# Transformer encoder layer with two local attention branches and gated projections

A Trainium2 kernel in Tile, and a series of changes to it. Each change is traced through the code, then its result is given.

The kernel splits each fp32 operand into a rounded high part and a remainder, so that several TensorE products rebuild the precision, and it forms the up projection and the input projection of blocks 0 and 1 from seven block products each. Windowed attention (`attn_a`) and attention on a grid 64 columns wide (`attn_b`) run as generators that `drive` keeps two deep, while `paced` places the remaining projection steps of `fill` behind recorded matmuls. Queries, keys, values, gates and block results pass through DRAM tiles between the phases. On-chip pools are opened and closed on the left and right sides, and a tile of a later pool waits until the earlier tiles in its bytes are released. PSUM is one set of eight banks, under the tags `mm`, `s`, `pt` and `av` from the attention phase to the output projection, and as `pm0` to `pm7` after it.

## The inputs

The reference program's inputs, by name, type and shape:

~~~text
x: float32 [1, 2048, 1024]
norm_mix: float32 [1, 1024]
w_in: float32 [1, 1024, 4352]
b_gate: float32 [1, 2048]
sink: float32 [1, 8]
rpb: float32 [1, 8, 15, 31]
w_proj_a: float32 [1, 512, 1024]
w_proj_b: float32 [1, 512, 1024]
w_out: float32 [1, 1024, 1024]
norm_mlp: float32 [1, 1024]
w_up: float32 [1, 1024, 4096]
w_down: float32 [1, 4096, 1024]
norm_final: float32 [1024]
~~~

## The kernel

This version passes the check below. Parts that the changes do not touch are left out, as marked.

~~~python
from contextlib import ExitStack, nullcontext
import concourse.bass as bass
import concourse.tile as tile
from concourse import mybir
from concourse.masks import make_identity
from concourse._compat import with_exitstack
F32 = mybir.dt.float32
F32R = mybir.dt.float32r
AF = mybir.ActivationFunctionType
ALU = mybir.AluOpType
PSUM = bass.MemoryType.PSUM
DRAM = bass.MemoryType.DRAM
D = 1024
S = 2048
HD = 64
AH = 8
BH = 8
FF = 4096
EPS = 1e-6
P = 128
KC = D // P
NB = 4
BT = 512
ROWS = 32
GW = 64
NEG = -1.0e30
O_QA, O_KA, O_VA, O_QB, O_KB, O_VB, O_GA, O_GB = 0, 512, 640, 768, 1280, 1792, 2304, 3328
B_R0 = [0, 4, 12, 20]
B_NR = [12, 16, 16, 12]
B_C0 = [0, 8, 24, 40]
B_W = [24, 32, 32, 24]
B_USE = [(0, 1), (0, 2), (0, 2), (1, 2), (1, 2), (2, 2), (2, 2), (3, 1)]
T_ROWS = 26
T_RO = 12
T_COFF = [8, 8, 8, 15]
T_W = [24, 32, 32, 24]
JT = [0, 1, 1, 2]
IT = [0, 1, 1, 2]
def bias_layout():
    off, at = {}, 0
    start = []
    for j in (0, 1, 3):
        start.append(at)
        for i in (0, 1, 3):
            off[(JT[j], IT[i])] = at - start[-1]
            at += B_NR[i] * B_W[j]
        start.append(at)
    return off, start, at
# ... lines 49 to 74 left out
def encoder_layer(ctx, tc, x, norm_mix, w_in, b_gate, sink, rpb, w_pa, w_pb, w_out,
                  norm_mlp, w_up, w_down, norm_final, dist_a, mask_b, out):
    nc = tc.nc
    V, A, G, PE, SY = nc.vector, nc.scalar, nc.gpsimd, nc.tensor, nc.sync
    def pool(name, side=None, space=None, stack=None):
        kw = {"reuse_waits": "tile"} if space is not DRAM else {}
        if side:
            kw["side"] = side
        if space:
            kw["space"] = space
        return (stack or ctx).enter_context(tc.tile_pool(name=name, bufs=1, **kw))
    def pools(stack, side, tags, name):
        return {t: pool(f"{name}_{t}", side=side, stack=stack) for t in tags}
    cp = pool("cp", side="left")
# ... lines 89 to 91 left out
    def psum(tag, bufs):
        n_ps[0] += 1
        return pps[tag].tile([P, 512], F32, tag=tag, bufs=bufs, name=f"{tag}_{n_ps[0]}")
    n_t = [0]
    def T(pl, shape, dt, tag, bufs):
        n_t[0] += 1
        pl = pl[tag] if isinstance(pl, dict) else pl
        return pl.tile(shape, dt, tag=tag, bufs=bufs, name=f"{tag}_{n_t[0]}")
    ident = cp.tile([P, P], F32, name="ident")
    make_identity(nc, ident)
    g_mix = cp.tile([P, KC], F32, name="g_mix")
    g_mlp = cp.tile([P, KC], F32, name="g_mlp")
    bg = cp.tile([P, 16], F32, name="bg")
    sink_t = cp.tile([P, AH], F32, name="sink_t")
    power = cp.tile([P, 1], F32, name="power")
    G.memset(power, -0.5)
    warm = cp.tile([P, 1], F32, name="warm")
    G.memset(warm, 1.0)
    A.activation(warm, warm, AF.Square)
    def flipped(t):
        (step, n), _ = t.ap
        return bass.AP(t.tensor, t.offset + P - 1, [[step, n], [P, 4], [-16, 8], [-1, 16]])
    def bcast(ap1d, n):
        return bass.AP(ap1d.tensor, ap1d.offset, [[0, P], [1, n]])
    qs_a = [[dp.tile([P, 8, 4, P], F32, name=f"qs_a{g}{m}") for m in range(2)] for g in range(2)]
    ks_a = [dp.tile([2, P, S // 2], F32, name=f"ks_a{m}") for m in range(2)]
    vs_a = [dp.tile([2, P, 8, P], F32, name=f"vs_a{m}") for m in range(2)]
    qs_b = [dp.tile([2, P, 4, 4, P], F32, name=f"qs_b{t}") for t in range(4)]
    ks_b = [dp.tile([2, P, S], F32, name=f"ks_b{t}") for t in range(4)]
    vs_b = [dp.tile([4 * GW, 4, 512], F32, name=f"vs_b{t}") for t in range(4)]
    h1d = [dp.tile([D, BT], F32, name=f"h1d{b}") for b in range(2)]
    zg = [[dp.tile([2, D, BT], F32, name=f"zg{b}")] for b in range(NB)]
    y_a = [dp.tile([256, S], F32, name=f"y_a{g}") for g in range(2)]
    y_b = [dp.tile([P, S], F32, name=f"y_b{t}") for t in range(4)]
    x2d = [dp.tile([BT, D], F32, name=f"x2d{b}") for b in range(NB)]
    tabs = [dp.tile([BH, T_ROWS * w], F32, name=f"tab{n}") for n, w in enumerate((24, 32, 24))]
    pending = []
    def put(dst, src):
        pending.append((dst, src))
    def flush(keep=0):
        while len(pending) > keep:
            A.dma_start(*pending.pop(0))
    def split_weights(raw, hl):
        A.copy(hl[:, 0], raw)
        G.tensor_tensor(out=hl[:, 1], in0=raw, in1=hl[:, 0].bitcast(F32), op=ALU.subtract)
    def slice_of(parts):
        raw = T(wp, [P, KC, P], F32, "raw", 3)
        at = 0
        for ap, n in parts:
            SY.dma_start(raw[:, at : at + n, :], ap.rearrange("(k p) f -> p k f", p=P))
            at += n
        hl = T(wp, [P, 2, KC, P], F32R, "whl", 2)
        split_weights(raw, hl)
        return hl
    def cols(w, c, n=P):
        return w[:, c : c + n]
    def mm3(ps, lh, ll, rh, rl, first, last):
        PE.matmul(ps, lh, rh, start=first, stop=False)
        PE.matmul(ps, lh, rl, start=False, stop=False)
        PE.matmul(ps, ll, rh, start=False, stop=last)
    def feature_tile(ps, hl, pages):
        hi, lo = pages
        for k in range(KC):
            mm3(ps, hl[:, 0, k, :], hl[:, 1, k, :], hi[k // 4][:, k % 4, :], lo[k // 4][:, k % 4, :],
                k == 0, k == KC - 1)
    last_dma = [None]
    def load_tile(pl, tag, bufs, rows):
        t = T(pl, [P, D], F32, tag, bufs)
        last_dma[0] = SY.dma_start(t, rows).ins
        return t
    def rstd_of(pl, t, jp=None):
        st = T(pl, [P, 4], F32, "st", 4)
        junk = T(pl if jp is None else jp, [P, 512], F32, "junk", 1)
        for n in range(2):
            A.activation(junk, t[:, n * 512 : (n + 1) * 512], AF.Square, accum_out=st[:, n : n + 1])
        r = st[:, 2 : 3]
        V.scalar_tensor_tensor(out=r, in0=st[:, 0:1], scalar=D * EPS, in1=st[:, 1:2], op0=ALU.add, op1=ALU.add)
        G.tensor_tensor(out=r, in0=r, in1=power, op=ALU.pow)
        return r
    def normalised(pl, tiles, jp=None):
        for t in tiles:
            V.tensor_scalar(t, t, rstd_of(pl, t, jp), float(D) ** 0.5, ALU.mult, ALU.mult)
    def turned(ps, tiles, k):
        for t in range(4):
            PE.transpose(ps[:, t * P : (t + 1) * P], tiles[t][:, k * P : (k + 1) * P], ident)
    def add(eng, out, a, b, op=ALU.add):
        return eng.tensor_tensor(out=out, in0=a, in1=b, op=op).ins
    def split(src, hi, lo, eng):
        A.copy(hi, src)
        eng.tensor_tensor(out=lo, in0=src, in1=hi.bitcast(F32), op=ALU.subtract)
    def mm3s(ps, lh, ll, rh, rl, first, last):
        PE.matmul(ps, lh, rh, start=first, stop=False, skip_group_check=True)
        PE.matmul(ps, lh, rl, start=False, stop=False, skip_group_check=True)
        PE.matmul(ps, ll, rh, start=False, stop=last, skip_group_check=True)
    def halves(t):
        return t[:, 0:2], t[:, 2:4]
    def ring(stack, tag, shape, dt, bufs, side="right"):
        pl = pool(f"r_{tag}", side=side, stack=stack)
        return lambda: T(pl, shape, dt, tag, bufs)
    PAGE = [P, 4, BT]
# ... lines 192 to 199 left out
    def zbank(pl, bufs=1):
        n_ps[0] += 1
        return pl.tile([P, 512], F32, tag="b", bufs=bufs, name=f"zb_{n_ps[0]}")
# ... lines 203 to 214 left out
    kvw = ring(s_kv, "kvw", [P, 4, 256], F32, 2)
    xp.update(pools(s_kv, "right", ("junk", "st"), "x0"))
    class Junk(dict):
        def __missing__(self, tag):
            return self
        def tile(self, *a, **k):
            return in_e()[:, 0]
    def x_tiles(pl, b, bufs):
        out = []
        for t in range(4):
            xt = T(pl, [P, D], F32, "xin", bufs)
            r = b * BT + t * P
            last_dma[0] = SY.dma_start(xt, xf[r : r + P]).ins
            out.append(xt)
        return out
    ORDER = (1, 2, 5, 6, 7, 4, 3)
    def in_weights(c, w):
        return [row_half(c, w, p) for p in range(2)]
    def in_left(ws, w):
        a11, a21 = ws[0][:, :, 0:w], ws[0][:, :, w : 2 * w]
        a12, a22 = ws[1][:, :, 0:w], ws[1][:, :, w : 2 * w]
        def parts(src, eng):
            hl = in_whl()[:, :, :, 0:w]
            split(src, hl[:, 0], hl[:, 1], eng)
            return hl
        s1, s2 = None, None
        for n in ORDER:
# ... lines 242 to 250 left out
            yield parts({1: a11, 2: a12, 5: s1, 6: s2, 7: a21, 4: a22, 3: a12}[n], G if n in (4, 3) else V)
    def v_parts(col, b, vt, p2, v2):
        for t in range(4):
            PE.transpose(p2[:, t * P : (t + 1) * P], vt[:, t * P : (t + 1) * P], ident)
        if col == O_VA:
            vv = v2.rearrange("p (e t z d) -> p e t z d", e=2, t=4, z=2)
            p2v = p2.rearrange("p (t e d) -> p e t d", t=4, e=2)
            dst = vs_a[b // 2].rearrange("e p c d -> p e (c d)")[:, :, b % 2 * BT : (b % 2 + 1) * BT]
            out = [(dst, v2.rearrange("p (e d) -> p e d", e=2))]
        else:
            vv = v2.rearrange("p (r e c z d) -> p r e c z d", r=2, e=2, c=2, z=2)
            p2v = p2.rearrange("p (c r e d) -> p r e c d", c=2, r=2, e=2)
            dst = vs_b[(col - O_VB) // P].rearrange("(x r s) b f -> x r s b f", r=2, s=2)
            out = [(dst[:, :, i, b], v2[i * GW : (i + 1) * GW].rearrange("p (r f) -> p r f", r=2)) for i in range(2)]
        z = 3 if col == O_VA else 4
        hi, lo = (vv[(slice(None),) * z + (n,)] for n in range(2))
        A.copy(hi.bitcast(F32R), p2v)
        V.tensor_tensor(out=lo.bitcast(F32R), in0=p2v, in1=hi, op=ALU.subtract)
        return out
    def qk_parts(col, b, src, t2):
        th, tl = t2[:, 0], t2[:, 1]
        if O_QB <= col < O_VB:
            if col < O_KB:
                pv = src.rearrange("p (r j c) -> p j r c", r=8, j=4)
                hv, hr, lr = (flipped(t) for t in (th, th.bitcast(F32R), tl.bitcast(F32R)))
            else:
                pv = src.rearrange("p (q r x) -> p q r x", q=2, r=4)
                hv, hr, lr = (t.rearrange("p (q x r) -> p q r x", q=2, r=4)
                              for t in (th, th.bitcast(F32R), tl.bitcast(F32R)))
            A.copy(hr, pv)
            V.tensor_tensor(out=lr, in0=pv, in1=hv, op=ALU.subtract)
        else:
            scale = 1.0 if col == O_KA else 0.125
            A.activation(th.bitcast(F32R), src, AF.Copy, scale=scale)
            V.scalar_tensor_tensor(out=tl.bitcast(F32R), in0=src, scalar=scale, in1=th,
                                   op0=ALU.mult, op1=ALU.subtract)
        parts = [(e, t2[e * 64 : e * 64 + 64]) for e in range(2)]
        if col < O_KA:
            dst, h = qs_a[col // 256][b // 2], col // P % 2 * 2
            dst = dst.rearrange("(z p) i h q -> z p i h q", z=2)
            return [(dst[z, :, b % 2 * 4 : b % 2 * 4 + 4, h + e, :], t[:, z].rearrange("p (i q) -> p i q", i=4))
                    for e, t in parts for z in range(2)]
        if O_QB <= col < O_KB:
            dst = qs_b[(col - O_QB) // P]
            return [(dst[e, z * 64 : z * 64 + 64, :, b, :], t[:, z].rearrange("p (j q) -> p j q", j=4))
                    for e, t in parts for z in range(2)]
        dst, o = (ks_a[b // 2], b % 2 * BT) if col == O_KA else (ks_b[(col - O_KB) // P], b * BT)
        return [(dst[e].rearrange("(z p) t -> p z t", z=2)[:, :, o : o + BT], t) for e, t in parts]
    def is_v(col):
        return col == O_VA or O_VB <= col < O_GA
    def in_result(col, b, src, in_psum):
        if col < O_VB and col != O_VA:
            for dst, t in qk_parts(col, b, src, in_e()):
                SY.dma_start(dst, t)
            return
        if in_psum:
            t = in_e()[:, 0]
            A.copy(t, src)
            src = t
        if is_v(col):
            for dst, t in v_parts(col, b, src, zbank(tpool, 2), in_v2()):
                SY.dma_start(dst, t)
        else:
            f = (col - O_GA) // P
            SY.dma_start(zg[b][0][f // 8, (f % 8) * P : (f % 8 + 1) * P, :], src)
    def in_quad(c, w, lf, right, ybanks=ypool, zbanks=zpool):
        na = w // P
        x, y, z = [None] * 2, [None] * 2, [None] * 2
        c1, u2, c22 = [None] * 2, [None] * 2, [None] * 2
        for n in ORDER:
            hl, (rh, rl) = next(lf), right[n]
            for a in range(na):
                if n == 1:
# ... lines 324 to 341 left out
                elif n == 7:
                    c22[a] = in_c()
                    add(V, c22[a], ps, c1[a])
                    add(V, c22[a], z[a], c22[a])
                    in_result(second, 1, c22[a], False)
                elif n == 4:
                    add(V, c1[a], ps, c1[a])
# ... lines 349 to 353 left out
    def scaled(out, ps, k):
        A.activation(out, ps, AF.Copy, scale=g_mix[:, k : k + 1])
    def scaled_less(out, ps, k, t):
        V.scalar_tensor_tensor(out=out, in0=ps, scalar=g_mix[:, k : k + 1], in1=t, op0=ALU.mult, op1=ALU.subtract)
    QUADS = [(O_KA, P), (O_QA, 256), (O_QB, 256), (O_KB, 256), (O_VB, 256)]
    QUADS += [(O_GA + n * BT, 256) for n in range(4)]
    def row_half(c, w, p):
        t = kvw() if w == P else in_raw()
        SY.dma_start(t, w_in[0][p * BT : (p + 1) * BT, c : c + 2 * w].rearrange("(k p) f -> p k f", p=P))
        return t
# ... lines 364 to 383 left out
    t1, t3 = in_raw(), in_raw()
    for o, h, l in zip(halves(t1), *map(halves, right[1])):
        add(G, o, h.bitcast(F32), l.bitcast(F32))
    quad0 = in_quad(*QUADS[0], in_left(ws0, P), right, xpool[1:], xpool[:1])
    quad1 = in_quad(*QUADS[1], in_left(ws1, 256), right)
    next(quad0)
    next(quad0)
# ... lines 391 to 393 left out
    for n in (5, 3, 6):
        right[n] = (in_page[n](), in_page[n]())
    def page_parts(n, t, eng):
        for s, h, l in zip(halves(t), *map(halves, right[n])):
            split(s, h, l, eng)
    for k in range(KC):
# ... lines 400 to 407 left out
        else:
            h, l = (t[:, kk] for t in right[3])
            scaled(h, ps, k)
            scaled_less(t1[:, kk], ps, k, t1[:, kk])
            scaled_less(t3[:, kk], ps, k, t3[:, kk])
            scaled_less(l, ps, k, h.bitcast(F32))
    s_x.close()
    in_page.update({n: ring(s_z, f"zh{n}", PAGE, F32R, 2, "left") for n in (7, 4)})
    for n in (7, 4):
        right[n] = (in_page[n](), in_page[n]())
    next(quad0)
    next(quad1)
    page_parts(6, t1, V)
    for o, h, l in zip(halves(t1), *map(halves, right[2])):
        add(V, o, h.bitcast(F32), o, ALU.subtract)
        add(V, o, o, l.bitcast(F32))
# ... lines 424 to 429 left out
    for _ in range(2):
        next(quad0)
        next(quad1)
    s_kv.close()
    xp = pools(s_z, "right", ("xin", "st"), "x2")
    ws = in_weights(*QUADS[2])
    def bias_tables():
        rp = rpb[0]
        for n, (w, lo_rel) in enumerate(((24, -8), (32, -8), (24, -15))):
            tb = in_e()[0:BH].rearrange("h a b -> h (a b)")[:, 0 : T_ROWS * w]
            tb3 = tb.rearrange("h (r w) -> h r w", w=w)
            G.memset(tb, 0.0)
            ncol = min(w, 15 - lo_rel + 1)
            first = 15 + lo_rel
            SY.dma_start(tb3[:, T_RO - 7 : T_RO + 8, 0:ncol], rp[:, :, first : first + ncol])
            G.tensor_scalar(tb, tb, 8.0, 1.0, ALU.mult, ALU.mult)
            SY.dma_start(tabs[n], tb)
    for q in range(2, len(QUADS)):
        if q == 7:
            bias_tables()
        lf = list(in_left(ws, 256))
        if q + 1 < len(QUADS):
            ws = in_weights(*QUADS[q + 1])
        if q in (4, 5):
            b = q - 2
            xt = x_tiles(xp, b, 4)
            normalised(xp, xt, Junk())
            for k in range(KC):
                ps = zbank(tpool, 2)
                turned(ps, xt, k)
                ht = in_e()[:, 0]
                scaled(ht, ps, k)
                SY.dma_start(h1d[b - 2][k * P : (k + 1) * P, :], ht)
        for _ in in_quad(*QUADS[q], iter(lf), right):
            pass
    s_z.close()
    s_zp.close()
    s_pp = ExitStack()
    pps.update({t: pool(f"pp_{t}", space=PSUM, stack=s_pp) for t in ("mm", "s", "pt", "av")})
    s_w = ExitStack()
    wp = pools(s_w, "right", ("raw", "whl", "z", "v2"), "w")
    s_h = ExitStack()
    hpl = [pool(f"hT{n}", side="left", stack=s_h) for n in range(4)]
    s_a = ExitStack()
    ap_ = pools(s_a, "left", ("ka1", "va1", "qa", "sa", "ph", "pl", "ya", "sta"), "a")
    ap_.update(pools(s_a, "right", ("dist", "biasa0", "va0", "ka0", "biasa1"), "a"))
    hp = {}
    for b in (2, 3):
        hi, lo = [], []
        for p in range(2):
            h, l = (T(hpl[2 * (b - 2) + p], PAGE, F32R, "hT", 2) for _ in range(2))
            for n, (hh, ll) in enumerate(zip(halves(h), halves(l))):
                raw = T(wp, [P, KC, P], F32, "raw", 3).rearrange("p (k a) c -> p k (a c)", k=2)
                r = p * BT + n * 256
                SY.dma_start(raw, h1d[b - 2][r : r + 256, :].rearrange("(k p) t -> p k t", p=P))
                split(raw, hh, ll, V)
            hi.append(h)
            lo.append(l)
        hp[b] = hi, lo
    def qk_tile(col, scale, tiled=False):
        hl = slice_of([(cols(w_in[0], col), KC)])
        yield
        for b in (2, 3):
            ps = psum("mm", 2)
            feature_tile(ps, hl, hp[b])
            out = qk_parts(col, b, ps, T(wp, [P, 2, BT], F32, "z", 2))
            for dst, t in out:
                SY.dma_start(dst, t)
            yield
    def v_tile(col):
        hl = slice_of([(cols(w_in[0], col), KC)])
        yield
        for b in (2, 3):
            ps = psum("mm", 2)
            feature_tile(ps, hl, hp[b])
            vt = T(wp, [P, 2, BT], F32, "z", 2)[:, 0]
            A.copy(vt, ps)
            out = v_parts(col, b, vt, psum("mm", 2), T(wp, [P, 1024], F32, "v2", 1))
            for dst, t in out:
                SY.dma_start(dst, t)
            yield
    dist = T(ap_, [P, 384], F32, "dist", 1)
    SY.dma_start(dist, dist_a)
    bias_a = [None] * 2
    def make_bias_a(g):
        t = T(ap_, [P, 4, 384], F32, f"biasa{g}", 1)
        for h in range(4):
            G.tensor_scalar(t[:, h], dist, 2.0 ** -(4 * g + h + 1), 1.0, ALU.mult, ALU.mult)
        bias_a[g] = t
    done, began = [], []
    kas = [T(ap_, [P, 2, S], F32R, f"ka{g}", 1) for g in range(2)]
    vas = [T(ap_, [P, 16, P], F32R, f"va{g}", 1) for g in range(2)]
    def load_kv(g, m):
        k, kd = kas[g][:, :, m * (S // 2) : (m + 1) * (S // 2)], ks_a[m][g]
        SY.dma_start(k[:, 0].bitcast(F32), kd)
        SY.dma_start(k[0:64, 1].bitcast(F32), kd[64:128])
        SY.dma_start(k[64:128, 1].bitcast(F32), kd[0:64])
        SY.dma_start(vas[g][:, 8 * m : 8 * m + 8].bitcast(F32), vs_a[m][g])
    def attn_a(g, i):
        c0, c1 = (1 if i == 0 else 0), (2 if i == 15 else 3)
        lo, hi = c0 * P, c1 * P
        n = hi - lo
        base = (i - 1) * P
        q = T(ap_, [P, 4, P], F32R, "qa", 3)
        began.append(SY.dma_start(q.bitcast(F32), qs_a[g][i // 8][:, i % 8]).ins)
        ka, v = kas[g], vas[g]
        s = T(ap_, [P, 4, 384], F32, "sa", 4)
        st = T(ap_, [P, 5, 4], F32, "sta", 6)
        mx, nm, sm, es, ri = (st[:, k, :] for k in range(5))
        for h in range(4):
            ps = psum("s", 3)
            PE.matmul(ps[:, :n], q[:, h, :], ka[:, 0, base + lo : base + hi], start=True, stop=False)
            PE.matmul(ps[:, :n], q[:, h, :], ka[:, 1, base + lo : base + hi], start=False, stop=True)
            V.tensor_tensor_reduce(out=s[:, h, lo:hi], in0=ps[:, :n], in1=bias_a[g][:, h, lo:hi], scale=1.0,
                                   scalar=sink_t[:, 4 * g + h : 4 * g + h + 1], op0=ALU.add, op1=ALU.max,
                                   accum_out=mx[:, h : h + 1])
        V.tensor_scalar(nm, mx, -1.0, None, ALU.mult)
        V.tensor_tensor(out=es, in0=sink_t[:, 4 * g : 4 * g + 4], in1=nm, op=ALU.add)
        A.activation(es, es, AF.Exp)
        for h in range(4):
            A.activation(s[:, h, lo:hi], s[:, h, lo:hi], AF.Exp, bias=nm[:, h : h + 1], accum_out=sm[:, h : h + 1])
        V.tensor_tensor(out=sm, in0=sm, in1=es, op=ALU.add)
        V.reciprocal(ri, sm)
        for h in range(4):
            G.tensor_scalar(s[:, h, lo:hi], s[:, h, lo:hi], ri[:, h : h + 1], 1.0, ALU.mult, ALU.mult)
        yield
        po = psum("av", 1)
        for c in range(c0, c1):
            pt = psum("pt", 2)
            for h in range(4):
                PE.transpose(pt[:, h * P : (h + 1) * P], s[:, h, c * P : (c + 1) * P], ident)
            ph = T(ap_, [P, 512], F32R, "ph", 3)
            pl = T(ap_, [P, 512], F32R, "pl", 3)
            A.copy(ph, pt)
            V.tensor_tensor(out=pl, in0=pt, in1=ph.bitcast(F32), op=ALU.subtract)
            PE.matmul(po, v[:, i - 1 + c, :], ph, start=c == c0, stop=False)
            last = PE.matmul(po, v[:, i - 1 + c, :], pl, start=False, stop=c == c1 - 1).ins
        done.append(last)
        t = T(ap_, [64, 512], F32, "ya", 2)
        A.copy(t, po[64:128, :])
        V.tensor_tensor(out=t, in0=po[0:64, :], in1=t, op=ALU.add)
        flush()
        put(y_a[g].rearrange("(h d) t -> d h t", d=64)[:, :, i * P : (i + 1) * P],
            t.rearrange("d (h q) -> d h q", h=4))
    def chain(gens):
        now = None
        for g in gens:
            next(g)
            if now is not None:
                yield from now
            now = g
        yield from now
    def drive(units, live, last, ahead=2):
        for u in units:
            next(u)
            live.append(u)
            if len(live) > ahead:
                next(live.pop(0), None)
        while last and live:
            next(live.pop(0), None)
    def paced(filler, pieces, total, lag):
        for n in pieces:
            at = n * 32 // total - lag
            with tc.issue_after(done[at]) if at >= 0 else nullcontext():
                next(filler, None)
    def gate_tile(f, blocks):
        hl = slice_of([(cols(w_in[0], O_GA + f * P), KC)])
        yield
        for b in blocks:
            ps = psum("mm", 2)
            feature_tile(ps, hl, hp[b])
            z = T(wp, [P, 2, BT], F32, "z", 2)[:, 0]
            A.copy(z, ps)
            A.dma_start(zg[b][0][f // 8, (f % 8) * P : (f % 8 + 1) * P, :], z)
            yield
    dense = [qk_tile(O_KA, 1.0), v_tile(O_VA)]
    dense += [qk_tile(O_QA + t * P, 0.125) for t in range(4)]
    for t in range(4):
        dense.append(qk_tile(O_KB + t * P, 0.125))
        dense.append(qk_tile(O_QB + t * P, 1.0, tiled=True))
        dense.append(v_tile(O_VB + t * P))
    fill = chain(dense + [gate_tile(f, (2, 3)) for f in range(16)])
    for g in (1, 0):
        make_bias_a(g)
    live = []
    for g in (1, 0):
        load_kv(g, 0)
    drive((attn_a(g, i) for g in (1, 0) for i in range(7)), live, False)
    paced(fill, range(12), 24, 3)
    flush()
    for g in range(2):
        load_kv(g, 1)
    drive((attn_a(g, i) for g in range(2) for i in range(7, 16)), live, True)
    paced(fill, range(12, 24), 24, 3)
    del done[:]
    flush()
    s_a.close()
    s_b = ExitStack()
    bp = pools(s_b, "right", ("masks", "braw", "biass", "biasl", "kb0", "qb", "kb1"), "b")
    bp.update(pools(s_b, "left", ("vb", "sb", "phb", "plb", "yb", "stb"), "b"))
    boff, bstart, btotal = bias_layout()
    masks = T(bp, [P, btotal], F32, "masks", 1)
    with tc.issue_after(began[20]):
        SY.dma_start(masks, mask_b)
    jstart = {0: bstart[0], 1: bstart[2], 2: bstart[4]}
    def make_bias_b(h, jt):
# ... lines 636 to 639 left out
        first = h * T_ROWS * w + (T_RO - 11) * w + (B_C0[j] - 16 * j - 15 + T_COFF[j])
        src = bass.AP(tabs[jt].tensor, tabs[jt].offset + first, [[w, 8], [1, 16], [1, 16 * w]])
        with tc.issue_after(began[20]):
            SY.dma_start(raw, src)
        for i in (0, 1, 3):
            n = B_NR[i] * w
# ... lines 646 to 652 left out
    def load_k(h):
        k = T(bp, [P, 2, S], F32R, f"kb{h % 2}", 1)
        kd = ks_b[h // 2][h % 2]
        SY.dma_start(k[:, 0].bitcast(F32), kd)
        SY.dma_start(k[0:64, 1].bitcast(F32), kd[64:128])
        SY.dma_start(k[64:128, 1].bitcast(F32), kd[0:64])
        return k
    def attn_b(h, j, k, bias):
# ... lines 661 to 669 left out
        st = T(bp, [P, 4, 4], F32, "stb", 6)
        mx, nm, sm, ri = (st[:, n, :] for n in range(4))
        kv = k.rearrange("p z (q f) -> p z q f", q=8)
        s = []
        for i in range(4):
            n = B_NR[i] * w
            ps = psum("s", 3)
            for z in range(2):
                PE.matmul(ps[:, :n], q[:, i, :],
                          kv[:, z, B_R0[i] // 4 : (B_R0[i] + B_NR[i]) // 4, 4 * B_C0[j] : 4 * (B_C0[j] + w)],
                          start=z == 0, stop=z == 1)
            o = boff[(jt, IT[i])]
            si = T(bp, [P, 512], F32, "sb", 12)
            V.tensor_tensor_reduce(out=si[:, :n], in0=ps[:, :n], in1=bias[:, o : o + n], scale=1.0, scalar=-3.0e38,
                                   op0=ALU.add, op1=ALU.max, accum_out=mx[:, i : i + 1])
            s.append(si)
        V.tensor_scalar(nm, mx, -0.125, None, ALU.mult)
        for i in range(4):
            n = B_NR[i] * w
            A.activation(s[i][:, :n], s[i][:, :n], AF.Exp, bias=nm[:, i : i + 1], scale=0.125, accum_out=sm[:, i : i + 1])
        V.reciprocal(ri, sm)
        for i in range(4):
            n = B_NR[i] * w
            G.tensor_scalar(s[i][:, :n], s[i][:, :n], ri[:, i : i + 1], 1.0, ALU.mult, ALU.mult)
        yield
        flush()
        po = psum("av", 1)
        first = True
        for pair in range(4):
            pt = psum("pt", 2)
            at, pieces = 0, []
            for c in (2 * pair, 2 * pair + 1):
                i0, ni = B_USE[c]
                for i in range(i0, i0 + ni):
                    rr = (4 * c - B_R0[i]) * w
                    PE.transpose(pt[:kp, at + (i - i0) * P : at + (i - i0 + 1) * P], s[i][:, rr : rr + kp], ident)
                pieces.append((c, i0, ni, at))
                at += ni * P
            ph = T(bp, [P, 512], F32R, "phb", 3)
            pl = T(bp, [P, 512], F32R, "plb", 3)
            A.copy(ph[:kp, :at], pt[:kp, :at])
            V.tensor_tensor(out=pl[:kp, :at], in0=pt[:kp, :at], in1=ph[:kp, :at].bitcast(F32), op=ALU.subtract)
            if pair == 0:
                pieces.reverse()
            for c, i0, ni, o in pieces:
                for z, src in enumerate((ph, pl)):
                    last = PE.matmul(po[:, i0 * P : (i0 + ni) * P], v[:kp, c, :],
                              src[:kp, o : o + ni * P], start=first, stop=(c == 7 and z == 1),
                              skip_group_check=True).ins
                    first = False
        done.append(last)
        y = T(bp, [64, BT], F32, "yb", 2)
# ... lines 722 to 725 left out
    def all_b():
        for h in range(BH):
            k = load_k(h)
            for j in range(4):
                if j != 2:
                    bias = make_bias_b(h, JT[j])
                u = attn_b(h, j, k, bias)
                next(u)
                yield u
    def ahead_of(units, n):
        ready = []
        for u in units:
            ready.append(u)
            if len(ready) > n:
                yield ready.pop(0)
        yield from ready
    units = ahead_of(all_b(), 1)
    drive((next(units) for _ in range(15)), live, False)
    paced(fill, range(20), 40, 4)
    flush()
    drive(units, live, True)
    flush()
    s_b.close()
    s_pg = ExitStack()
    p4 = pools(s_pg, "right", ("page", "yraw", "z"), "m")
    def load_y(b):
        yh, yl = [], []
        for n in range(2):
            h = T(p4, [P, 4, BT], F32R, "page", 4)
            l = T(p4, [P, 4, BT], F32R, "page", 4)
            for c in range(4):
                raw = T(p4, [P, BT], F32, "yraw", 6)
                src = (y_a[c // 2][(c % 2) * P : (c % 2 + 1) * P] if n == 0 else y_b[c])[:, b * BT : (b + 1) * BT]
                SY.dma_start(raw, src)
                hc, lc = h[:, c], l[:, c]
                if n == 1:
                    raw = flipped(raw)
                    hc, lc = (t.rearrange("p (r j c) -> p j r c", r=8, j=4) for t in (hc, lc))
                A.copy(hc, raw)
                V.tensor_tensor(out=lc, in0=raw, in1=hc.bitcast(F32), op=ALU.subtract)
            yh.append(h)
            yl.append(l)
        return yh, yl
    first_y = load_y(0)
    paced(fill, range(20, 44), 40, 4)
    s_h.close()
    h2d = [dp.tile([D, BT], F32, name=f"h2d{b}") for b in range(NB)]
    s_wo = ExitStack()
    pwo = pool("pwo", side="left", stack=s_wo)
    ph2 = pool("ph2", side="left", stack=s_wo)
    p4x = pools(s_wo, "left", ("xr", "junk", "st", "mh", "ml"), "m")
    wo = []
    def load_wo(n):
        rv = T(p4x, [P, D], F32, "xr", 4)
        SY.dma_start(rv, w_out[0][n * P : (n + 1) * P, :])
        hl = T(pwo, [P, 2, D], F32R, "wo", 8)
        A.copy(hl[:, 0], rv)
        V.tensor_tensor(out=hl[:, 1], in0=rv, in1=hl[:, 0].bitcast(F32), op=ALU.subtract)
        wo.append(hl)
    def x2_tiles(pl, tag, bufs, b):
        return [load_tile(pl, tag, bufs, x2d[b][t * P : (t + 1) * P]) for t in range(4)]
    pms = []
    n_b = [0]
    def bank():
        n_b[0] += 1
        return pms[(n_b[0] - 1) % 8].tile([P, 512], F32, tag="b", bufs=1, name=f"b_{n_b[0]}")
    ats = [None] + [[dp.tile([P, 2, BT], F32, name=f"at{n}_{k}") for k in range(16)] for n in range(1, 8)]
    s_up = ExitStack()
    up_page, up_rings = {}, {}
    def up_homes(*tags):
        made = {}
        for t in tags:
            shape, dt, bufs = {"raw": (PAGE, F32, 5), "whla": ([P, 2, 4, 256], F32R, 1), "whlb": ([P, 2, 4, 256], F32R, 2),
                               "S": ([P, 4, 256], F32, 2), "rb": (PAGE, F32, 1), "chunk": ([P, BT], F32, 4),
                               "c": ([P, BT], F32, 11)}.get(t, (PAGE, F32R, 2))
            made[t] = ring(s_up, f"u{t}", shape, dt, bufs)
            if t[:2] == "bh":
                up_page[int(t[2])] = made[t]
        up_rings.update(made)
    n_whl = [0]
    def up_whl():
        n_whl[0] += 1
        return (up_rings["whla"] if n_whl[0] % 3 == 1 else up_rings["whlb"])()
    def up_weights(q):
        ws = []
        for p in range(2):
            w = up_rings["raw"]()
            SY.dma_start(w, w_up[0][p * BT : (p + 1) * BT, q * BT : (q + 1) * BT].rearrange("(k p) f -> p k f", p=P))
            ws.append(w)
        return ws
    def up_left(ws):
        a11, a21 = ws[0][:, :, 0:256], ws[0][:, :, 256:512]
        a12, a22 = ws[1][:, :, 0:256], ws[1][:, :, 256:512]
        out = {}
        def parts(src, eng):
            hl = up_whl()
            split(src, hl[:, 0], hl[:, 1], eng)
            return hl
        out[1] = parts(a11, V)
# ... lines 825 to 837 left out
    h2s_d = {n: dp.tile([BT, BT], F32, name=f"h2sum{n}") for n in (5, 6, 7, 4)}
    def ahead(k):
        b = {}
        for j, p in ((0, 0), (1, 0), (1, 1), (0, 1)):
            b[p, j] = up_rings["chunk"]()
            SY.dma_start(b[p, j], h2d[2 + j][p * BT + k * P : p * BT + (k + 1) * P, :])
        t1, t3, t2, t4 = b[0, 0], b[0, 1], b[1, 1], b[1, 0]
        for n, out, x, y in ((5, t1, t3, t1), (7, t3, t2, t3), (6, t2, t2, t1), (4, t4, t4, t2)):
            yield
            add(V, out, x, y, ALU.subtract)
            SY.dma_start(h2s_d[n][k * P : (k + 1) * P, :], out)
    def up_right(m):
        right = {}
        def block(b, j, p):
            SY.dma_start(b, h2d[2 * m + j][p * BT : (p + 1) * BT, :].rearrange("(k p) t -> p k t", p=P))
            return b
        def parts(n, src):
            hi, lo = up_page[n](), up_page[n]()
            for s, h, l, e in zip(halves(src), halves(hi), halves(lo), (V, G if m and n in (4, 3) else V)):
                split(s, h, l, e)
            right[n] = (hi, lo)
        def less(out, a, c):
            for o, x, y in zip(halves(out), halves(a), halves(c)):
                add(V, o, x, y, ALU.subtract)
        def made(n):
            b = up_rings["raw"]()
            SY.dma_start(b, h2s_d[n].rearrange("(k p) t -> p k t", p=P))
            return b
# ... lines 866 to 892 left out
        parts(3, b22)
    def squared(c, src=None):
        A.activation(c, c if src is None else src, AF.Relu)
        A.activation(c, c, AF.Square)
    def up_quad(m, q, lf, right, spread):
        x, y, z = [None] * 2, [None] * 2, [None] * 2
        c1, u2, c11, c22 = [None] * 2, [None] * 2, [None] * 2, [None] * 2
        def keep(n, a, c):
            SY.dma_start(ats[n][2 * q + a][:, m], c)
# ... lines 902 to 953 left out
    def up_start():
        up_homes("raw", "whla", "whlb", "bh1", "bh5", "S")
        rights = up_right(0)
        next(rights)
        started.extend((rights, up_left(up_weights(0))))
    for b in range(NB):
# ... lines 960 to 962 left out
        for f in range(8):
            hl = slice_of([(cols(w_pa[0], f * P), 4), (cols(w_pb[0], f * P), 4)])
            parts = []
            for n in range(2):
                ps = psum("mm" if n == 0 else "s", 2 if n == 0 else 3)
                for c in range(4):
                    mm3(ps, hl[:, 0, 4 * n + c, :], hl[:, 1, 4 * n + c, :], yh[n][:, c], yl[n][:, c], c == 0, c == 3)
                g = T(wp, [P, 2, BT], F32, "z", 2)[:, 0] if n else T(p4, [P, BT], F32, "z", 4)
                SY.dma_start(g, zg[b][0][n, f * P : (f + 1) * P, :])
                A.activation(g, g, AF.Sigmoid, bias=bg[:, 8 * n + f : 8 * n + f + 1])
                V.tensor_tensor(out=g, in0=ps, in1=g, op=ALU.mult)
                parts.append(g)
            G.tensor_tensor(out=parts[0], in0=parts[0], in1=parts[1], op=ALU.add)
            A.copy(mh[:, f], parts[0])
            V.tensor_tensor(out=ml[:, f], in0=parts[0], in1=mh[:, f].bitcast(F32), op=ALU.subtract)
            if b == 0:
                load_wo(f)
        if b == NB - 1:
            s_pg.close()
            s_w.close()
            up_start()
        tiles = []
        for t in range(4):
            row0 = b * BT + t * P
            xt = load_tile(p4x, "xr", 4, xf[row0 : row0 + P])
            for c in range(2):
                xc = xt[:, c * BT : (c + 1) * BT]
                ps = psum("pt", 2)
                for k in range(KC):
                    mm3(ps, mh[:, k, t * P : (t + 1) * P], ml[:, k, t * P : (t + 1) * P],
                        wo[k][:, 0, c * BT : (c + 1) * BT], wo[k][:, 1, c * BT : (c + 1) * BT], k == 0, k == KC - 1)
                V.tensor_tensor(out=xc, in0=ps, in1=xc, op=ALU.add)
            flush()
            put(x2d[b][t * P : (t + 1) * P], xt)
            tiles.append(xt)
        flush()
        normalised(p4x, tiles)
        for k in range(KC):
            ps = psum("av", 1) if b < NB - 1 or k % 3 == 0 else psum("pt", 2)
            for t in range(4):
                PE.transpose(ps[:, t * P : (t + 1) * P], tiles[t][:, k * P : (k + 1) * P], ident)
            ht = T(ph2, [P, BT], F32, "h2s", 2)
            A.activation(ht, ps, AF.Copy, scale=g_mlp[:, k : k + 1])
            put(h2d[b][k * P : (k + 1) * P, :], ht)
            flush(1)
    flush()
    s_wo.close()
    s_pp.close()
    pms.extend(pool(f"pm{i}", space=PSUM) for i in range(8))
    up_homes("bh6", "bh2", "bh3", "chunk", "rb", "c", "bh7", "bh4")
    rights, lf = started
    for m in range(2):
        right = next(rights)
        if m:
            lf = up_left(up_weights(0))
        next(rights, None)
        ws = None
        for q in range(8):
# ... lines 1021 to 1026 left out
            if q < 7:
                ws = up_weights(q + 1)
            up_quad(m, q, lf, right, spread)
    s_up.close()
    s_dn = ctx.enter_context(ExitStack())
# ... lines 1032 to 1043 left out
    X, Y, Z, W = ([r() for _ in range(8)] for r in rows)
    SY.dma_start(gf, bcast(norm_final, D))
    G.tensor_scalar(gf, gf, float(D) ** 0.5, 1.0, ALU.mult, ALU.mult)
    def left(n, k, part=None):
        raw, hl = da(), dah()
        use = slice(0, 2) if part is None else slice(part, part + 1)
        SY.dma_start(raw[:, use], ats[n][k][:, use])
        split(raw[:, use], hl[:, 0, use], hl[:, 1, use], V)
        return hl
    def w_block(k, p, j):
        f = 4 * (k // 2) + 2 * p + k % 2
        w = dw()
        SY.dma_start(w, w_down[0][f * P : (f + 1) * P, j * BT : (j + 1) * BT])
        return w
    t2 = [None] * 16
    def make_t2(k):
        b11, b12, b22 = w_block(k, 0, 0), w_block(k, 0, 1), w_block(k, 1, 1)
        t2[k] = t2_()
        add(V, b12, b22, b12, ALU.subtract)
        add(V, t2[k], b12, b11)
    def right_raw(n, k):
        if n == 6:
            return t2[k]
        w = w_block(k, *{1: (0, 0), 2: (1, 0), 7: (0, 0), 5: (1, 1), 3: (1, 1), 4: (1, 0)}[n])
        if n not in (7, 5, 4):
            return w
        t = dt()
        add(V, t, *((t2[k], w) if n == 7 else (w, t2[k])), ALU.subtract)
        return t
    def right_(n, k):
        hl = dwh()
        split(right_raw(n, k), hl[:, 0], hl[:, 1], V)
        return hl
    def row_of(i, t):
        return (t // 4) * 1024 + i * BT + (t % 4) * P
    def add_x2(c, i, j, t):
        r = row_of(i, t)
        xt = x2_()
        SY.dma_start(xt, x2d[r // BT][r % BT : r % BT + P, j * BT : (j + 1) * BT])
        add(V, c, c, xt)
    sums = {}
    def squares(c, i, j, t):
        if (i, t) not in sums:
            sums[i, t] = st_()
        junk = junk_()
        A.activation(junk, c, AF.Square, accum_out=sums[i, t][:, j : j + 1])
# ... lines 1090 to 1101 left out
    def early(c, i, t):
        j = i
        squares(c, i, j, t)
        add(V, c, c, gf[:, j * BT : (j + 1) * BT], ALU.mult)
# ... lines 1106 to 1138 left out
            def products(t, k):
                at = slice((t % 4) * P, (t % 4 + 1) * P)
                mm3s(banks[t], lf[:, 0, t // 4, at], lf[:, 1, t // 4, at], rt[:, 0], rt[:, 1], k == 0, k == 15)
# ... lines 1142 to 1165 left out
_INS = ["x", "norm_mix", "w_in", "b_gate", "sink", "rpb", "w_proj_a", "w_proj_b", "w_out",
        "norm_mlp", "w_up", "w_down", "norm_final"]
_OUTS = [((1, 2048, 1024), "float32")]
def kernel(**inputs):
# ... lines 1170 to 1178 left out
    for name, a in named:
        arrays[f"in_{name}_dram"] = a
        args.append(nc.dram_tensor(f"in_{name}_dram", a.shape, _mybir.dt.from_np(a.dtype), kind="ExternalInput").ap())
    for i, (shape, dtype) in enumerate(_OUTS):
        dt = _mybir.dt.from_np(_np.dtype(dtype))
        args.append(nc.dram_tensor(f"out_{i}_dram", shape, dt, kind="ExternalOutput").ap())
# ... lines 1185 to 1190 left out
~~~

## The check

Each version is built for the chip and then run in the instruction-level simulator with its race detector on. The run must end, and the outputs must be finite and agree with the reference within bounds. A version can fail by a data race (a PSUM bank conflict among them), a semaphore race, a deadlock, NaN or inf, wrong values, a read of memory that it has not written, or a refusal by the build. The simulator fills memory that was never written with NaN and refuses most reads of bytes that still belong to an earlier tile. Tile gives a tile its slot at its first write; tiles of one tag take their slots in the order in which the code first writes them, while other ready work may be reordered; a deadlock over slots is found when the kernel is built.

## Change 1, to the kernel above

This one passes the check and is taken as given; a later change starts from it.

~~~diff
--- before.py
+++ after.py
@@ -471,8 +471,7 @@
     s_h = ExitStack()
     hpl = [pool(f"hT{n}", side="left", stack=s_h) for n in range(4)]
     s_a = ExitStack()
-    ap_ = pools(s_a, "left", ("ka1", "va1", "qa", "sa", "ph", "pl", "ya", "sta"), "a")
-    ap_.update(pools(s_a, "right", ("dist", "biasa0", "va0", "ka0", "biasa1"), "a"))
+    ap_ = pools(s_a, "left", ("biasa1", "ka1", "va1", "sa", "ph", "pl", "ya", "sta", "qa", "ka0", "va0", "biasa0", "dist"), "a")
     hp = {}
     for b in (2, 3):
         hi, lo = [], []
@@ -609,12 +608,12 @@
         dense.append(qk_tile(O_QB + t * P, 1.0, tiled=True))
         dense.append(v_tile(O_VB + t * P))
     fill = chain(dense + [gate_tile(f, (2, 3)) for f in range(16)])
-    for g in (1, 0):
+    for g in range(2):
         make_bias_a(g)
     live = []
-    for g in (1, 0):
+    for g in range(2):
         load_kv(g, 0)
-    drive((attn_a(g, i) for g in (1, 0) for i in range(7)), live, False)
+    drive((attn_a(g, i) for g in range(2) for i in range(7)), live, False)
     paced(fill, range(12), 24, 3)
     flush()
     for g in range(2):
@@ -741,7 +740,7 @@
         yield from ready
     units = ahead_of(all_b(), 1)
     drive((next(units) for _ in range(15)), live, False)
-    paced(fill, range(20), 40, 4)
+    paced(fill, range(22), 44, 4)
     flush()
     drive(units, live, True)
     flush()
@@ -767,7 +766,7 @@
             yl.append(l)
         return yh, yl
     first_y = load_y(0)
-    paced(fill, range(20, 44), 40, 4)
+    paced(fill, range(22, 44), 44, 4)
     s_h.close()
     h2d = [dp.tile([D, BT], F32, name=f"h2d{b}") for b in range(NB)]
     s_wo = ExitStack()
@@ -998,7 +997,7 @@
         flush()
         normalised(p4x, tiles)
         for k in range(KC):
-            ps = psum("av", 1) if b < NB - 1 or k % 3 == 0 else psum("pt", 2)
+            ps = psum("av", 1) if b < NB - 1 else psum("s", 3)
             for t in range(4):
                 PE.transpose(ps[:, t * P : (t + 1) * P], tiles[t][:, k * P : (k + 1) * P], ident)
             ht = T(ph2, [P, BT], F32, "h2s", 2)
~~~

## Change 2, on top of change 1

~~~diff
--- before.py
+++ after.py
@@ -740,7 +740,7 @@
         yield from ready
     units = ahead_of(all_b(), 1)
     drive((next(units) for _ in range(15)), live, False)
-    paced(fill, range(22), 44, 4)
+    paced(fill, range(20), 40, 4)
     flush()
     drive(units, live, True)
     flush()
@@ -766,7 +766,7 @@
             yl.append(l)
         return yh, yl
     first_y = load_y(0)
-    paced(fill, range(22, 44), 44, 4)
+    paced(fill, range(20, 44), 40, 4)
     s_h.close()
     h2d = [dp.tile([D, BT], F32, name=f"h2d{b}") for b in range(NB)]
     s_wo = ExitStack()
@@ -997,7 +997,7 @@
         flush()
         normalised(p4x, tiles)
         for k in range(KC):
-            ps = psum("av", 1) if b < NB - 1 else psum("s", 3)
+            ps = psum("av", 1) if b < NB - 1 or k % 3 == 0 else psum("pt", 2)
             for t in range(4):
                 PE.transpose(ps[:, t * P : (t + 1) * P], tiles[t][:, k * P : (k + 1) * P], ident)
             ht = T(ph2, [P, BT], F32, "h2s", 2)
~~~

The change restores the pacing of 20 steps out of 40 for `fill` beside `attn_b`, and the last block's transposes return to the `av` and `pt` banks. Two things are to be checked: whether every `done[at]` that `paced` reads exists and `fill` is drained before `s_h.close()`, and whether the alternating `av` and `pt` tiles get and release their banks without a circular wait.

After `del done[:]`, `drive` runs 15 units and leaves two in `live`, so 13 entries exist. With 20 steps of 40, n = 19 gives 608 // 40 - 4 = 11, which is recorded. The second `paced` follows `drive(units, live, True)`, when all 8 × 4 = 32 units are recorded, and n = 43 gives 34 - 4 = 30. `fill` holds 18 dense and 16 gate tiles and passes on two yields of each, 68 in all; 24 are spent beside `attn_a` and 20 + 24 = 44 here. The 68th yield stands behind the last tile's second block, so no read of `hp` remains to be traced at `s_h.close()`.

In the last block k = 0, 3, 6 take the single `av` bank and k = 1, 2, 4, 5, 7 the two `pt` banks. Tile 3 waits for activation 0 and tile 6 for activation 3; tiles 4, 5 and 7 wait for activations 1, 2 and 4. Activation k needs its own four transposes and the `h2s` slot of step k-2, whose store `flush(1)` issued in step k-1. Beyond its own transposes, every wait among these steps points to a smaller k, so each bank is handed on.

Verdict: it passes the check.

Result: the version passed the check.

## Change 3, on top of change 2

~~~diff
--- before.py
+++ after.py
@@ -269,14 +269,9 @@
         return out
     def qk_parts(col, b, src, t2):
         th, tl = t2[:, 0], t2[:, 1]
-        if O_QB <= col < O_VB:
-            if col < O_KB:
-                pv = src.rearrange("p (r j c) -> p j r c", r=8, j=4)
-                hv, hr, lr = (flipped(t) for t in (th, th.bitcast(F32R), tl.bitcast(F32R)))
-            else:
-                pv = src.rearrange("p (q r x) -> p q r x", q=2, r=4)
-                hv, hr, lr = (t.rearrange("p (q x r) -> p q r x", q=2, r=4)
-                              for t in (th, th.bitcast(F32R), tl.bitcast(F32R)))
+        if O_QB <= col < O_KB:
+            pv = src.rearrange("p (r j c) -> p j r c", r=8, j=4)
+            hv, lv, hr, lr = (flipped(t) for t in (th, tl, th.bitcast(F32R), tl.bitcast(F32R)))
             A.copy(hr, pv)
             V.tensor_tensor(out=lr, in0=pv, in1=hv, op=ALU.subtract)
         else:
@@ -442,7 +437,6 @@
             ncol = min(w, 15 - lo_rel + 1)
             first = 15 + lo_rel
             SY.dma_start(tb3[:, T_RO - 7 : T_RO + 8, 0:ncol], rp[:, :, first : first + ncol])
-            G.tensor_scalar(tb, tb, 8.0, 1.0, ALU.mult, ALU.mult)
             SY.dma_start(tabs[n], tb)
     for q in range(2, len(QUADS)):
         if q == 7:
@@ -682,10 +676,10 @@
             V.tensor_tensor_reduce(out=si[:, :n], in0=ps[:, :n], in1=bias[:, o : o + n], scale=1.0, scalar=-3.0e38,
                                    op0=ALU.add, op1=ALU.max, accum_out=mx[:, i : i + 1])
             s.append(si)
-        V.tensor_scalar(nm, mx, -0.125, None, ALU.mult)
+        V.tensor_scalar(nm, mx, -1.0, None, ALU.mult)
         for i in range(4):
             n = B_NR[i] * w
-            A.activation(s[i][:, :n], s[i][:, :n], AF.Exp, bias=nm[:, i : i + 1], scale=0.125, accum_out=sm[:, i : i + 1])
+            A.activation(s[i][:, :n], s[i][:, :n], AF.Exp, bias=nm[:, i : i + 1], accum_out=sm[:, i : i + 1])
         V.reciprocal(ri, sm)
         for i in range(4):
             n = B_NR[i] * w
~~~

The change sends the `O_KB` columns through the scaled branch of `qk_parts` and drops the factor 8 on `tabs` and the factor 0.125 in `attn_b`. Two things are to be checked: whether scores, bias and `nm` in `attn_b` share one scale, and whether `ks_b` holds its tokens in the order that the `kv` slice `4 * B_C0[j] : 4 * (B_C0[j] + w)` reads.

With `O_QB <= col < O_KB` as the condition, the `O_KB` columns reach the last branch, where `scale` is 0.125 for every column but `O_KA`. Keys are stored times 0.125 while `O_QB` queries are copied unscaled, so `ps` holds one eighth of the product. `tabs` now carries the bias times 1, `nm` is `-1.0` times the maximum, and `AF.Exp` applies no scale. Scores, bias and `nm` share one scale, so this place holds.

The version it starts from stored keys through `t.rearrange("p (q x r) -> p q r x", q=2, r=4)`: in each 256 tokens, column x and row r stood at 4x + r. The last branch stores them at 64r + x. `attn_b` still slices `4 * B_C0[j] : 4 * (B_C0[j] + w)`. For j = 0 that is 0:96, meant as columns 0 to 23 of four rows. It now fetches all 64 columns of row 0 and columns 0 to 31 of row 1, and none of rows 2 and 3. The count stays 96, so every shape fits, but `v_parts` still stores values under `(x r s)`, column outermost. Weights from the wrong keys multiply other tokens' values, and the output is wrong.

Verdict: it gives wrong values.

Result: the version gave wrong values.

~~~text
output 0 (1, 2048, 1024): relative error 1.018e+00 (under 2e-2 is asked for); farthest at (0, 209, 26): 26.28822135925293 for -16.59263801574707
~~~

## Change 4, to the kernel above

~~~diff
--- before.py
+++ after.py
@@ -741,7 +741,7 @@
         yield from ready
     units = ahead_of(all_b(), 1)
     drive((next(units) for _ in range(15)), live, False)
-    paced(fill, range(20), 40, 4)
+    paced(fill, range(22), 44, 4)
     flush()
     drive(units, live, True)
     flush()
@@ -767,7 +767,7 @@
             yl.append(l)
         return yh, yl
     first_y = load_y(0)
-    paced(fill, range(20, 44), 40, 4)
+    paced(fill, range(22, 44), 44, 4)
     s_h.close()
     h2d = [dp.tile([D, BT], F32, name=f"h2d{b}") for b in range(NB)]
     s_wo = ExitStack()
@@ -998,7 +998,7 @@
         flush()
         normalised(p4x, tiles)
         for k in range(KC):
-            ps = psum("av", 1) if b < NB - 1 or k % 3 == 0 else psum("pt", 2)
+            ps = psum("av", 1) if b < NB - 1 else psum("s", 3)
             for t in range(4):
                 PE.transpose(ps[:, t * P : (t + 1) * P], tiles[t][:, k * P : (k + 1) * P], ident)
             ht = T(ph2, [P, BT], F32, "h2s", 2)
~~~

The change spreads the `fill` steps beside `attn_b` as 22 and 22 out of 44, and takes the last block's `h2d` transposes from the three `s` banks. Two things are to be checked: whether each `done[at]` in `paced` is already recorded and orders no step behind work that needs it, and whether the `s` tiles are read and released before `pm2` to `pm4` take those banks.

Fifteen units pass `drive` with two kept in `live`, so 13 entries stand in `done` at the first call. There n = 21 gives 672 // 44 - 4 = 11. The second call has all 32 entries, and n = 43 gives 31 - 4 = 27. Steps 0 to 11 are the six dense tiles of t = 2 and 3, read by heads 4 to 7, which begin at unit 16. `ahead_of` has traced only units 0 to 15 by then, and these steps wait for nothing later than `done[4]`, so for units of heads 0 and 1 at most. Later steps are gate tiles, which write `zg`, and `zg` is read only in the block loop. The 22 + 22 steps are the 44 left of 68.

The tags hold 2 + 3 + 2 + 1 = 8 banks. Eight `s` tiles pass through three of them, each written by four transposes and read by one `A.activation`; tile k waits for activation k-3. Each activation's `h2s` slot is freed by a store issued one step earlier. `pms` opens after `s_pp.close()`, and a `pm` tile's first write follows the release of the `s` tile beneath, which depends on that activation. None of these activations needs a `pm` bank.

Verdict: it passes the check.

Result: the version passed the check.
